# A change to a kernel

A Trainium2 kernel in raw Bass. Each change is traced through the code before it is run; then its result is given, and at the end why.

## The inputs

From the reference program:

~~~python
D_MODEL = 2048
BATCH = 1
SEQ = 512
DEPTH = 2
GRID_W = 64
CTX_LEN = 256
HEAD_DIM = 128
HALF_DIM = HEAD_DIM // 2
AXIS_FREQS = HEAD_DIM // 4
ROPE_THETA = 10000.0
N_HEADS_A = 8
N_KV_A = 2
N_HEADS_B = 8
N_KV_B = 2
G_A = N_HEADS_A // N_KV_A
G_B = N_HEADS_B // N_KV_B
Q_BLOCK = 128
WINDOW = 128
BAND = Q_BLOCK + 2 * WINDOW
ATTN_SCALE = HEAD_DIM ** -0.5
NEG_INF = -1e30
Q_W = (N_HEADS_A + N_HEADS_B) * HEAD_DIM
KV_A_W = N_KV_A * HEAD_DIM
KV_B_W = N_KV_B * HEAD_DIM
KV_W = 2 * KV_A_W + 2 * KV_B_W
ATTN_WIDTH = Q_W
EVEN_IN = Q_W + KV_W + ATTN_WIDTH
POOL_WIDTH = D_MODEL
POOL_SIZES = (2, 4, 8, 16)
N_POOL_GROUPS = len(POOL_SIZES)
POOL_GROUP = POOL_WIDTH // N_POOL_GROUPS
ODD_IN = 2 * POOL_WIDTH
EPS = 1e-6
N_EVEN = (DEPTH + 1) // 2
N_ODD = DEPTH // 2
DEPTH_2 = 1
SB_HEADS = D_MODEL // (2 * HEAD_DIM)
RET_HEADS = D_MODEL // (2 * HEAD_DIM)
SB_WIDTH = SB_HEADS * HEAD_DIM
RET_WIDTH = RET_HEADS * HEAD_DIM
MIX_WIDTH = SB_WIDTH + RET_WIDTH
RET_CHUNK = 128
def setup_inputs(seed=0):
    out = dict(first_inputs(seed))
    for name, value in second_inputs(seed + 1).items():
        if name != "x":
            out[name + "_2"] = value
    return out
def setup_inputs(seed=0):
    import zlib
    import numpy as np
    out = dict(_drawn_inputs(seed))
    spreads = {}
    factors = {'ev_pre_g': 2.772,
     'ev_post_g': 3.002,
     'ev_q_norm': 8.0,
     'ev_k_norm': 8.0,
     'ev_sink': 8.0,
     'od_post_g': 3.659,
     'norm_gain_2': 4.48,
     'sb_q_gain_2': 8.0,
     'sb_k_gain_2': 8.0,
     'ret_norm_gain_2': 8.0}
    for name, (base, spread) in spreads.items():
        noise = np.random.default_rng([zlib.crc32(name.encode()), seed]).standard_normal(out[name].shape)
        drawn = base * np.exp(spread * noise) if base else spread * noise
        out[name] = __import__('jax').numpy.asarray(drawn.astype(out[name].dtype))
    for name, factor in factors.items():
        out[name] = (out[name] * factor).astype(out[name].dtype)
    return out
~~~

## The kernel

This version passes the check below. Parts that the changes do not touch are left out, as marked.

~~~python
from contextlib import ExitStack
import concourse.bass as bass
from concourse import mybir
F32 = mybir.dt.float32
F32R = mybir.dt.float32r
ALU = mybir.AluOpType
ACT = mybir.ActivationFunctionType
AX_X = mybir.AxisListType.X
P = 128
D = 2048
KT = 16
SEQ = 512
CTX = 256
EPS = 1e-6
SCALE = 128.0 ** -0.5
NAT_LOG_EXP = 6
INPUTS = [
    "x", "c", "ctx", "c_ctx", "ev_mod_w", "ev_mod_b", "ev_pre_g", "ev_post_g", "ev_w_in", "ev_q_norm",
    "ev_k_norm", "ev_sink", "ev_w_out", "od_mod_w", "od_mod_b", "od_pre_g", "od_post_g", "od_w_in",
    "od_pool_w", "od_pool_scale", "od_w_out", "c_2", "w_ada_2", "b_ada_2", "norm_gain_2", "w_in_2",
    "sb_q_gain_2", "sb_k_gain_2", "ret_norm_gain_2", "w_out_2",
]
TABLES = ["t_sq", "t_mask", "t_sb", "t_r4", "t_rope_a", "t_rope_b", "t_rcnt", "t_decay"]
class Line:
    def __init__(self, sem):
        self.sem, self.n, self.ops = sem, 0, []
    def do(self, fn, after=(), sig=True):
        if sig:
            self.n += 1
        self.ops.append((fn, [m for m in after if m is not None], self.sem if sig else None, 1))
        return (self.sem, self.n) if sig else None
    def dma(self, out, in_, slot, after=()):
        slot.n += 16
        self.ops.append((lambda e: e.dma_start(out, in_), [m for m in after if m is not None], slot.sem, 16))
        return (slot.sem, slot.n)
    def emit(self, eng):
        seen = {}
        for fn, after, sem, by in self.ops:
            for s, v in after:
                if seen.get(s.name, 0) < v:
                    eng.wait_ge(s, v)
                    seen[s.name] = v
            ins = fn(eng)
            if sem is not None:
                ins.then_inc(sem, by)
class Slot:
    def __init__(self, sem):
        self.sem, self.n = sem, 0
def program(nc, T, out):
    with ExitStack() as ctx:
        build(nc, ctx, T, out)
def build(nc, ctx, T, out):
    base = nc.sbuf_base
    end = nc.sbuf_usable_end
    arena = ctx.enter_context(nc.sbuf_tensor("arena", [P, (end - base) // 4 - 64], F32))
    del arena
    top = [(base + 63) // 64 * 64]
    def place(name, shape, dt, at=None):
        size = 4
        for s in shape[1:]:
            size *= s
        if at is None:
            at = top[0]
            top[0] += (size + 31) // 32 * 32
            assert top[0] <= end - 32, (name, top[0], end)
        return nc.alloc_sbuf_tensor_at(name, list(shape), dt, offset=at), at
    def sem(name):
        return ctx.enter_context(nc.semaphore(name))
    def slot(name):
        return Slot(sem(name))
    HHI, _ = place("HHI", [P, KT, SEQ], F32R)
    HLO, _ = place("HLO", [P, KT, SEQ], F32R)
    Y, y0 = place("Y", [P, KT, SEQ], F32)
    CLO, _ = place("CLO", [P, KT, CTX], F32R, y0)
    NR, NS = 3, 3
    RAW = [place(f"RAW{i}", [P, 4, 256], F32)[0] for i in range(NR)]
    WHI = [place(f"WHI{i}", [P, 4, 256], F32R)[0] for i in range(NS)]
    WLO = [place(f"WLO{i}", [P, 4, 256], F32R)[0] for i in range(NS)]
    MRAW = [place(f"MRAW{i}", [P, 4, 256], F32)[0] for i in range(2)]
    MACC = [place(f"MACC{i}", [P, 256], F32)[0] for i in range(2)]
    SQ2 = [place(f"SQ{i}", [P, SEQ], F32)[0] for i in range(2)]
    TM, _ = place("TM", [P, SEQ], F32)
    TY, _ = place("TY", [P, SEQ], F32)
    TT_, _ = place("TT", [P, SEQ], F32)
    IDN, _ = place("IDN", [P, P], F32)
    ONE, _ = place("ONE", [P, P], F32)
    CS, _ = place("CS", [P, SEQ], F32)
    SN, _ = place("SN", [P, SEQ], F32)
    MK, _ = place("MK", [P, 3, P], F32)
    COL, _ = place("COL", [P, 304], F32)
    MOD, _ = place("MOD", [P, 3, 48], F32)
    MODX, _ = place("MODX", [P, 32], F32)
    SC, _ = place("SC", [P, 48], F32)
    SM, _ = place("SM", [P, 64], F32)
    s0 = top[0]
    room = end - 32 - s0
    def scratch(name, shape, dt, off):
        size = 4
        for s in shape[1:]:
            size *= s
        assert off + size <= room, (name, off, size, room)
        return place(name, shape, dt, s0 + off)[0]
    K1 = 1024
    PR = [scratch(f"PR{i}", [P, P], F32, 46 * K1 - 1536 + i * 512) for i in range(3)]
    XN = [scratch(f"XN{i}", [P, D], F32, 16 * K1 + i * 8 * K1) for i in range(3)]
    CT = scratch("CT", [P, KT, CTX], F32, 0)
    KTA = scratch("KTA", [P, 4, 768], F32, 0)
    VV = scratch("VV", [P, 6, 512], F32, 12 * K1)
    PB = [scratch(f"PB{i}", [P, 768], F32, 24 * K1 + i * 3 * K1) for i in range(2)]
    PT = scratch("PT", [P, 6, SEQ], F32, 30 * K1)
    CHI = scratch("CHI", [P, KT, CTX], F32R, 24 * K1)
    ROW = [scratch(f"ROW{i}", [4, 256], F32, 40 * K1 + i * K1) for i in range(2)]
    SCR = scratch("SCR", [P, KT, 4], F32R, 42 * K1)
    SC4 = scratch("SC4", [P, KT, 4], F32, 42 * K1 + 256)
    SACC = scratch("SACC", [P, SEQ], F32, 44 * K1)
    XR = scratch("XR", [P, KT, SEQ], F32, 0)
    UP = [scratch(f"UP{i}", [P, 4, 544], F32, i * 8704) for i in range(3)]
    PHI = scratch("PHI", [P, 4, SEQ], F32R, 26112)
    PLO = scratch("PLO", [P, 4, SEQ], F32R, 26112 + 8192)
    RC = scratch("RC", [P, SEQ], F32, 26112 + 16384)
# ... lines 121 to 123 left out
    SPH = scratch("SPH", [P, 1280], F32R, 24 * K1)
    SPL = scratch("SPL", [P, 1280], F32R, 29 * K1)
    DK = scratch("DK", [P, SEQ], F32, 24 * K1)
    LS = scratch("LS", [P, SEQ], F32, 34 * K1)
    LSB = scratch("LSB", [P, SEQ], F32, 36 * K1)
    WB = [scratch(f"WB{i}", [P, SEQ], F32, 38 * K1 + i * 2 * K1) for i in range(2)]
    TA = [scratch(f"TA{i}", [P, SEQ], F32, 42 * K1 + i * 2 * K1) for i in range(2)]
    TRIR = scratch("TRIR", [P, P], F32R, 46 * K1)
    ONER = scratch("ONER", [P, P], F32R, 46 * K1 + 512)
    def bank(name, n=512):
        return ctx.enter_context(nc.psum_tensor(name, [P, n], F32))
    G = [[bank("G0"), bank("G1")], [bank("G2"), bank("G3")]]
    S = bank("S", 1024)
    TB = bank("TB")
    OB = bank("OB")
    pe, act, dve, pool, sp = (Line(sem(n)) for n in ("s_pe", "s_act", "s_dve", "s_pool", "s_sp"))
# ... lines 140 to 151 left out
    XS = nc.dram_tensor("x_spill", [P, KT, SEQ], F32)
    XO = [scratch(f"XO{i}", [P, SEQ], F32, 32 * K1 + i * 2 * K1) for i in range(4)]
    ofree = [None] * 4
    def write_out(q, x_free):
        cnt = 0
        for i in range(4):
            bank_, key = ((TB, "tb"), (OB, "ob"))[i % 2]
            for j in range(4):
                k = 4 * q + j
                m = tr(bank_[:, j * P:(j + 1) * P], Y[:, k, i * P:(i + 1) * P], [y_marks[k], tmp[key]], sig=j == 3)
            tmp[key] = (vcopy if i % 2 else acopy)(XO[i][:, :], bank_[:, :], [m, ofree[i]] + x_free)
            ofree[i] = pool.dma(out[0, i * P:(i + 1) * P, 512 * q:512 * q + 512], XO[i][:, :], s_out[i],
                                [tmp[key]])
            yield
    def emit_all():
        with nc.Block() as block:
            @block.sync
            def _(eng):
                sp.emit(eng)
            @block.gpsimd
            def _(eng):
                pool.emit(eng)
                for s in s_out + s_raw + s_mraw:
                    eng.wait_ge(s.sem, s.n)
                eng.wait_ge(s_spill.sem, s_spill.n)
            @block.scalar
            def _(eng):
                act.emit(eng)
            @block.vector
            def _(eng):
                dve.emit(eng)
            @block.tensor
            def _(eng):
                pe.emit(eng)
    def mm(o, l, r, start, stop, after=(), sig=False):
        return pe.do(lambda e: e.matmul(o, l, r, start=start, stop=stop, skip_group_check=True), after, sig)
    def tr(o, i, after=(), sig=False):
        return pe.do(lambda e: e.transpose(o, i, IDN[:, :]), after, sig)
    def af(o, i, f, after=(), bias=0.0, scale=1.0, acc=None):
        if acc is None:
            return act.do(lambda e: e.activation(o, i, f, bias=bias, scale=scale), after)
        return act.do(lambda e: e.activation(o, i, f, bias=bias, scale=scale, accum_out=acc), after)
    def acopy(o, i, after=(), scale=1.0):
        return act.do(lambda e: e.activation(o, i, ACT.Copy, scale=scale), after)
    def tt(o, a, b, op, after=()):
        return dve.do(lambda e: e.tensor_tensor(o, a, b, op), after)
    def ts(o, a, s1, s2, op0, op1, after=()):
        if op1 is None:
            return dve.do(lambda e: e.tensor_scalar(o, a, s1, None, op0), after)
        return dve.do(lambda e: e.tensor_scalar(o, a, s1, s2, op0, op1), after)
    def stt(o, a, s, b, op0, op1, after=()):
        return dve.do(lambda e: e.scalar_tensor_tensor(out=o, in0=a, scalar=s, in1=b, op0=op0, op1=op1), after)
    def vcopy(o, i, after=()):
        return dve.do(lambda e: e.tensor_copy(o, i), after)
    def vset(o, v, after=()):
        return dve.do(lambda e: e.memset(o, v), after)
    def f(t):
        return t.bitcast(F32)
    MUL, ADD, SUB, MAX, MIN = ALU.mult, ALU.add, ALU.subtract, ALU.max, ALU.min
    def weight(w, n0, nk=KT, k0=0):
        return [w[(k0 + c) * P:(k0 + c + 4) * P, n0:n0 + 256].rearrange("(t p) n -> p t n", p=P)
                for c in range(0, nk, 4)]
    def out_units(w):
        a, b = weight(w, 0), weight(w, 256)
        return [a[:3] + b[:3] + a[3:] + b[3:]] + [weight(w, 256 * i) for i in range(2, 8)]
# ... lines 217 to 240 left out
    def load_next():
        i = at["load"]
        if i < len(chunks):
            loaded[i] = sp.dma(RAW[i % NR][:, :, :], chunks[i], s_raw[i % NR], [raw_free[i % NR]])
            at["load"] += 1
    def split_next():
        i = at["split"]
        if i < len(chunks):
            r, s = i % NR, i % NS
            a = acopy(WHI[s][:, :, :], RAW[r][:, :, :], [loaded[i], split_free[s]])
            b = tt(WLO[s][:, :, :], RAW[r][:, :, :], f(WHI[s][:, :, :]), SUB, [a])
            raw_free[r] = b
            split[i] = (a, b)
            at["split"] += 1
            load_next()
    background = []
    def step(gens):
        for g in list(gens):
            try:
                next(g)
            except StopIteration:
                if g in background:
                    background.remove(g)
    def finish(g):
        if g in background:
            for _ in g:
                pass
            background.remove(g)
    bank_free = [[None, None], [None, None]]
    gates = [[], []]
    def gated(pair):
        while gates[pair]:
            finish(gates[pair].pop())
    def unit(work):
        u = at["unit"]
        at["unit"] += 1
        nch = len(units[u])
        at["pair"] += nch // 8 + 1
        done = None
        for c in range(nch):
            i = at["use"]
            at["use"] += 1
            while at["split"] < min(i + NS, len(chunks)) and at["split"] <= i:
                split_next()
            s = i % NS
            after = list(split[i])
            done = work(4 * c, WHI[s], WLO[s], c == 0, c == nch - 1, after)
            split_free[s] = done
            while at["split"] < min(i + NS, len(chunks)):
                split_next()
            step([mods])
        return done
    def gemm(hi, lo, ready, extra=None):
        pair = at["pair"] % 2
        gated(pair)
        banks, free = G[pair], bank_free[pair]
        def work(k0, wh, wl, first, last, after):
            done = None
            for nt in range(2):
                cols = slice(nt * P, nt * P + P)
                for j in range(4):
# ... lines 302 to 310 left out
                    mm(o, a, lo[:, k, :], False, False)
                    done = mm(o, b, hi[:, k, :], False, end, sig=(fin or end) and extra is None)
                    if extra is not None:
                        eo, ehi, elo, eready, efree = extra
                        w = [m for m in eready[k]]
                        if first and j == 0 and nt == 0:
# ... lines 317 to 345 left out
                    if k == 0:
                        w = w + [bank_free[pair][nt]]
                    o = G[pair][nt][:, :]
                    end = k == 15
                    mm(o, wh[:, j, cols], hi[:, k, :], k == 0, False, w)
                    mm(o, wh[:, j, cols], lo[:, k, :], False, False)
                    done = mm(o, wl[:, j, cols], hi[:, k, :], False, end, sig=end or (nt == 1 and j == 3))
                    if end:
                        ends[u].append(done)
                    if j % 2:
                        step(background)
            return done
        unit(work)
        return [((first_pair + u) % 2, G[(first_pair + u) % 2], ends[u]) for u in range(2)]
    def gemm_tok(tiles, outs, frees):
        def work(k0, wh, wl, first, last, after):
            done = None
            for i, (hi, lo, ready) in enumerate(tiles):
                for j in range(4):
                    k = k0 + j
                    w = after + [m for m in ready[k]]
                    begin = first and j == 0 and i % 2 == 0
                    if begin:
                        w = w + [frees[i // 2]]
                    mm(outs(i), hi(k), wh[:, j, :], begin, False, w)
                    mm(outs(i), lo(k), wh[:, j, :], False, False)
                    done = mm(outs(i), hi(k), wl[:, j, :], False, last and j == 3,
                              sig=i == len(tiles) - 1 and j == 3)
                step(background)
            return done
        return unit(work)
    sp.dma(IDN[:, :], T["t_sq"][0], s_cst)
    m_cst = sp.dma(ONE[:, :], T["t_sq"][1], s_cst)
    z0 = vset(PR[1][:, :], 0.0)
    z1 = vset(PR[2][:, :], 0.0)
    def params(pr, r, src, n, after=()):
        return (sp if pr else act).dma(PR[pr][r:r + n, :], src.rearrange("(t p) -> t p", p=P), s_par, after)
    params(0, 0, T["c"][0], 16)
    params(0, 16, T["c_ctx"], 16)
    params(0, 32, T["c_2"][0], 16)
    params(0, 48, T["ev_pre_g"][0], 16)
    params(0, 64, T["ev_post_g"][0], 16)
    params(0, 80, T["od_pre_g"][0], 16)
    params(0, 96, T["od_post_g"][0], 16)
    params(0, 112, T["norm_gain_2"][0], 16)
    params(1, 0, T["od_pool_scale"][0], 16, [z0, z1])
    params(1, 16, T["ret_norm_gain_2"][0], 8)
    params(1, 24, T["ev_q_norm"][0], 1)
    params(1, 25, T["ev_k_norm"][0], 1)
    params(1, 26, T["sb_q_gain_2"][0], 1)
    params(1, 27, T["sb_k_gain_2"][0], 1)
    params(1, 32, T["ev_mod_b"][0], 48)
    params(1, 80, T["od_mod_b"][0], 48)
    params(2, 0, T["b_ada_2"][0], 48)
    sp.dma(SM[0:4, 40:42], T["t_r4"], s_par)
    m_par = act.dma(SM[0:1, 0:8], T["ev_sink"], s_par)
    m_xn = [pool.dma(XN[i][:, :], T["ctx"][0, i * P:(i + 1) * P, :], s_xn[i]) for i in range(2)]
    m_xn.append(pool.dma(XN[2][:, :], T["x"][0, 0:P, :], s_xn[2]))
    m_rope = pool.dma(CS[:, :], T["t_rope_a"][0], s_rope)
    m_rope = pool.dma(SN[:, :], T["t_rope_a"][1], s_rope)
    m_mk = pool.dma(MK[:, 0:2, :], T["t_mask"].rearrange("a p n -> p a n"), s_tri)
    act.do(lambda e: e.add_instruction(mybir.InstLoadActFuncSet(
        act_func_set_id=NAT_LOG_EXP, name=nc.get_next_instruction_name(),
        engine=mybir.EngineType.Activation, ins=[], outs=[])), (), False)
    tr(TB[:, 0:P], PR[0][:, :], [m_cst, m_par])
    tr(TB[:, P:2 * P], PR[1][:, :])
    tr(TB[:, 2 * P:3 * P], PR[2][:, :])
    m_t = mm(TB[:, 384:392], ONE[0:1, :], SM[0:1, 0:8], True, True, sig=True)
    m_col = vcopy(COL[:, :], TB[:, 0:304], [m_t])
    m_snk = ts(SM[:, 8:16], TB[:, 384:392], -1.0, None, MUL, None, [m_t])
    m_snk = ts(SM[:, 16:24], TB[:, 384:392], 1.0, None, MUL, None, [m_snk])
    a1 = af(SC[:, :], COL[:, 0:48], ACT.Abs, [m_col])
    a1 = af(SC[:, :], SC[:, :], ACT.Exp, [a1], scale=-1.0)
    a1 = af(SC[:, :], SC[:, :], ACT.Ln, [a1], bias=1.0)
    d1 = stt(SC[:, :], COL[:, 0:48], 0.0, SC[:, :], MIN, SUB, [a1])
    a1 = af(SC[:, :], SC[:, :], ACT.Exp, [d1])
    m_sc = tt(SC[:, :], COL[:, 0:48], SC[:, :], MUL, [a1])
    scv = SC[:, :].rearrange("p (v k) -> p k v", k=KT)[:, :, 0:2]
    z2 = vset(SC4[:, :, :], 0.0, [m_col])
    z2 = vcopy(SC4[:, :, 0:2], scv, [z2, m_sc])
    a1 = acopy(SCR[:, :, 0:2], scv, [m_sc])
    m_scr4 = tt(SCR[:, :, 2:4], scv, f(SCR[:, :, 0:2]), SUB, [a1, z2])
    tmp = {"sq": [None, None], "chain": None, "tb": m_snk, "ob": None}
    def rstd(n, bank_ap, m_stat, count, extra=()):
        m = ts(TM[:, 0:n], bank_ap, 1.0 / count, EPS, MUL, ADD, [m_stat, tmp["chain"]] + list(extra))
        a = af(TY[:, 0:n], TM[:, 0:n], ACT.Ln, [m])
        a = af(TY[:, 0:n], TY[:, 0:n], ACT.Exp, [a], scale=-0.5)
        b = tt(TT_[:, 0:n], TY[:, 0:n], TY[:, 0:n], MUL, [a])
        b = stt(TT_[:, 0:n], TT_[:, 0:n], -0.5, TM[:, 0:n], MUL, MUL, [b])
        b = stt(TY[:, 0:n], TT_[:, 0:n], 1.5, TY[:, 0:n], ADD, MUL, [b])
        return m, b
    nat = [("c", 0), ("c", 1)] + [("x", i) for i in range(4)]
    xs = {}
    def x_prep():
        ring = [None] * 3
        bank2, key = [TB, OB], ["tb", "ob"]
        cnt = 0
        for n, (what, i) in enumerate(nat):
            r = n % 3
            if n >= 3:
                m_xn.append(pool.dma(XN[r][:, :], T["x"][0, i * P:(i + 1) * P, :], s_xn[r], [ring[r]]))
            for q in range(4):
                b = cnt % 2
                for j in range(4):
                    k = 4 * q + j
                    m = tr(bank2[b][:, j * P:(j + 1) * P], XN[r][:, k * P:(k + 1) * P],
                           [m_xn[n], tmp[key[b]], m_cst], sig=j == 3)
                dst = (CT if what == "c" else Y)[:, 4 * q:4 * q + 4, i * P:(i + 1) * P]
                src = bank2[b][:, :].rearrange("p (j n) -> p j n", j=4)
                if b:
                    tmp["ob"] = vcopy(dst, src, [m])
                else:
                    tmp["tb"] = acopy(dst, src, [m])
                cnt += 1
                if q % 2:
                    yield
            ring[r] = m
        both = [tmp["tb"], tmp["ob"]]
        xs["in"] = [m]
        xs["spill"] = pool.dma(XS.ap(), Y[:, :, :], s_spill, both)
        for name, tiles, n, bank_, key_ in (("x", Y, SEQ, TB, "tb"), ("c", CT, CTX, OB, "ob")):
            m = None
            for k in range(KT):
                m = stat_tile(tiles, n, k, both, bank_, tmp[key_])
                if k % 2:
                    yield
            tmp[key_], y_ = rstd(n, bank_[:, 0:n], m, D)
            yield
            for k in range(KT):
                if name == "x":
                    d = tt(Y[:, k, :], Y[:, k, :], TY[:, 0:n], MUL, [y_, xs["spill"]])
                else:
                    d = tt(CT[:, k, :], CT[:, k, :], TY[:, 0:n], MUL, [y_])
                if k % 2:
                    yield
            tmp["chain"] = d
            xs[name] = d
        yield
    def stat_tile(tiles, n, k, ready, bank, free):
        s = k % 2
        a = af(SQ2[s][:, 0:n], tiles[:, k, 0:n], ACT.Square, list(ready) + [tmp["sq"][s]])
        m = mm(bank[:, 0:n], ONE[:, :], SQ2[s][:, 0:n], k == 0, k == KT - 1, [a, free], sig=True)
        tmp["sq"][s] = m
        return m
    h_ready, hc_ready = [None] * KT, [None] * KT
    def split_tile(k, src, n, gain, shift, hi, lo, after, ready):
        s = k % 2
        d = ts(SQ2[s][:, 0:n], src, gain, shift, MUL, ADD, [tmp["sq"][s]] + list(after))
        a = act.do(lambda e: e.activation(hi, src, ACT.Identity, bias=shift, scale=gain), list(after))
        d = tt(lo, SQ2[s][:, 0:n], f(hi), SUB, [d, a])
        tmp["sq"][s] = d
        ready[k] = [d]
        return d
    ev_mw = T["ev_mod_w"][0]
    rings, rsem, rfree = RAW + MRAW, s_raw + s_mraw, [None] * 5
    order = [nb for i in range(8) for nb in (i, 8 + i)]
    jobs0 = [(nb, c) for nb in order for c in range(4)]
    arrived, parts0, sfree0 = {}, {}, [None] * NS
    rows_free, cols_free, row_m = [None, None], [None, None], {}
    mfree = [None, None]
    def direct(i):
        return i % 2 == 0
    nsplit = [0]
    def mod_load(i):
        if i < len(jobs0):
            nb, c = jobs0[i]
            arrived[i] = sp.dma(rings[i % 5][:, :, :], weight(ev_mw, 256 * nb)[c], rsem[i % 5], [rfree[i % 5]])
    def mod_split(i):
        if i < len(jobs0) and not direct(i):
            r, q = i % 5, nsplit[0] % NS
            nsplit[0] += 1
            a = acopy(WHI[q][:, :, :], rings[r][:, :, :], [arrived[i], sfree0[q]])
            b = tt(WLO[q][:, :, :], rings[r][:, :, :], f(WHI[q][:, :, :]), SUB, [a])
            parts0[i] = (q, b)
            rfree[r] = b
    def mod_cols(n):
        nb, b, a = row_m.pop(n)
        o = G[1][b]
        for nt in range(2):
            m = mm(o[:, 2 * nt:2 * nt + 2], ROW[b][:, nt * P:(nt + 1) * P], SM[0:4, 40:42], nt == 0, nt == 1,
                   [a, cols_free[b], m_par], sig=nt == 1)
        rows_free[b] = m
        v = o[:, 0:4].rearrange("p (n v) -> p v n", v=2)
        d = tt(MOD[:, 0, 2 * nb:2 * nb + 2], v[:, 0, :], COL[:, 160 + 2 * nb:162 + 2 * nb], ADD, [m, m_col])
        d = tt(MODX[:, 2 * nb:2 * nb + 2], v[:, 1, :], COL[:, 160 + 2 * nb:162 + 2 * nb], ADD, [m, d])
        cols_free[b] = d
        if nb >= 8:
            k = 2 * nb - 16
            d = stt(MOD[:, 0, 16 + k:18 + k], MOD[:, 0, 16 + k:18 + k], 1.0, COL[:, 48 + k:50 + k], ADD, MUL, [d])
            d = stt(MODX[:, 16 + k:18 + k], MODX[:, 16 + k:18 + k], 1.0, COL[:, 48 + k:50 + k], ADD, MUL, [d])
            queue.extend([(k, d), (k + 1, d)])
    queue = []
    def h_tile():
        k, d = queue.pop(0)
        m = split_tile(k, Y[:, k, :], SEQ, MOD[:, 0, 16 + k:17 + k], MOD[:, 0, k:k + 1], HHI[:, k, :],
                       HLO[:, k, :], [d, xs["x"]], h_ready)
        split_tile(k, CT[:, k, :], CTX, MODX[:, 16 + k:17 + k], MODX[:, k:k + 1], CHI[:, k, :], CLO[:, k, :],
                   [d, xs["c"], m] + xs["in"], hc_ready)
# ... lines 544 to 549 left out
    for i, (nb, c) in enumerate(jobs0):
# ... lines 551 to 568 left out
        if c == 3:
            a = acopy(ROW[b][:, :], row, [m, rows_free[b]])
            mfree[b] = a
            row_m[n] = (nb, b, a)
        if c == 1 and n > 0:
            mod_cols(n - 1)
        for _ in range(2):
# ... lines 576 to 578 left out
    for _ in prep:
# ... lines 580 to 594 left out
    def mod_stream():
# ... lines 596 to 598 left out
        turn = 0
        for name, w, layer, c0, nb0, nb1, bias in mod_jobs:
            for nb in range(nb0, nb1):
                d = None
                acc = MACC[turn % 2]
                for c in range(4):
# ... lines 605 to 611 left out
                    for j in range(4):
                        col = SC[:, c0 + 4 * c + j:c0 + 4 * c + j + 1]
                        if c == 0 and j == 0:
                            d = ts(acc[:, :], MRAW[r][:, j, :], col, None, MUL, None, [m_l, m_sc, free[turn % 2]])
                        else:
                            d = stt(acc[:, :], MRAW[r][:, j, :], col, acc[:, :], MUL, ADD, [m_l, d])
                    mraw_free[r] = d
                last = (name, nb, layer, bias, acc, d)
                turn += 1
        yield
        yield
        mod_reduce(*last)
        yield
    def mod_reduce(name, nb, layer, bias, acc, d):
        mm(TB[:, 0:1], acc[:, 0:P], ONE[:, 0:1], True, True, [d, tmp["tb"]])
        m = mm(TB[:, 1:2], acc[:, P:2 * P], ONE[:, 0:1], True, True, sig=True)
        v = tt(MOD[:, layer, 2 * nb:2 * nb + 2], TB[:, 0:2], COL[:, bias + 2 * nb:bias + 2 * nb + 2], ADD, [m])
        tmp["tb"] = v
        mod_done[(name, nb)] = v
        return m
# ... lines 632 to 635 left out
    m_hc = hc_ready[KT - 1][0]
    def norm_rope(src, dst, n, gcol, rope, after, fin):
        a = af(SQ2[1][:, 0:n], src, ACT.Square, list(after) + [tmp["sq"][1]])
        yield
        if gcol is not None:
# ... lines 641 to 645 left out
            yield
            d = stt(TM[:, 0:n], src, gcol, TY[:, 0:n], MUL, MUL, [y])
            cur = TM[:, 0:n]
            tmp["chain"] = d
        else:
            tmp["sq"][1] = a
            cur, d = src, a
        if rope:
            h = 64
            cl = cur
            d1 = tt(TT_[h:P, 0:n], cl[0:h, :], SN[0:h, 0:n], MUL, [d, m_rp[0], tmp["chain"]] + list(after))
            d2 = tt(TT_[0:h, 0:n], cl[h:P, :], SN[h:P, 0:n], MUL, [d1])
            d3 = tt(dst, cur, CS[:, 0:n], MUL, [d2])
            d4 = tt(dst, dst, TT_[:, 0:n], ADD, [d3])
        else:
            d4 = vcopy(dst, cur, [d])
        tmp["chain"] = d4
        fin.append(d4)
        yield
    def run(g):
        for _ in g:
            pass
# ... lines 668 to 675 left out
    for side in range(2):
        pair, banks, done = gemm(HHI, HLO, h_ready, (ctx_place, CHI, CLO, hc_ready, tmp["ob"]))
        ev = []
        for nt in range(2):
            kh = 2 * side + nt
            a = acopy(KTA[:, kh, 0:SEQ], banks[nt][:, :], [done[1]] + scr_free)
            bank_free[pair][nt] = a
            a2 = acopy(KTA[:, kh, SEQ:768], ctx_place(nt), [done[1]])
            tmp["ob"] = a2
            ev.append((kh, a, a2))
        parts = []
        for kh, a, a2 in ev:
            if side == 0:
                parts.append(chain([
                    norm_rope(KTA[:, kh, 0:SEQ], KTA[:, kh, 0:SEQ], SEQ, COL[:, 153:154], True, [a], kv_marks),
                    norm_rope(KTA[:, kh, SEQ:768], KTA[:, kh, SEQ:768], CTX, COL[:, 153:154], False, [a2],
                              kv_marks)]))
            else:
                parts.append(norm_rope_copy(norm_rope, KTA, kh, SQ2, tmp, a, kv_marks, vcopy))
        task = chain(parts)
        background.append(task)
        pair = at["pair"] % 2
# ... lines 698 to 701 left out
        for i, b in enumerate([G[pair][0], G[pair][1], OB]):
            a = acopy(VV[:, 2 * i:2 * i + 2, side * 256:side * 256 + 256],
                      b[:, :].rearrange("p (t n) -> p t n", t=2), [done] + scr_free)
            if i < 2:
# ... lines 706 to 712 left out
    def score_rows(h, q, qt, ready):
# ... lines 714 to 724 left out
        else:
# ... lines 726 to 730 left out
            if qt > 0:
                m = tt(S[:, lo_:lo_ + P], S[:, lo_:lo_ + P], MK[:, 0, :], ADD, [m, m_mk])
            if qt < 3:
                m = tt(S[:, 384:512], S[:, 384:512], MK[:, 1, :], ADD, [m, m_mk])
            jobs = [(t0 + j, lo_ + j * P) for j in range(nb)] + [(4, 512), (5, 640)]
        m_q = (pe.sem, pe.n)
        i = 24 + 4 * (buf["nm"] % 4)
        buf["nm"] += 1
        nm, rs = SM[:, i:i + 1], SM[:, i + 1:i + 2]
        src = S[:, lo_:768]
        d = dve.do(lambda e: e.tensor_reduce(nm, src, AX_X, MAX, negate=True), [m])
        if band:
            d = ts(nm, nm, SM[:, h:h + 1], None, MIN, None, [d, m_snk])
# ... lines 744 to 749 left out
        else:
            d = a
        d = dve.do(lambda e: e.reciprocal(rs, rs), [d])
        m_p = ts(PB[b][:, lo_:768], PB[b][:, lo_:768], rs, None, MUL, None, [d])
        return (qt, b, jobs, m_p), m_q
    def spread(qt, b, part, m_p, final, bank, key):
# ... lines 756 to 765 left out
        for x2, j, n in runs:
            dst = PT[:, j:j + n, qt * P:(qt + 1) * P]
            src = bank[:, x2 * P:(x2 + n) * P].rearrange("p (j n) -> p j n", j=n)
            tmp[key] = acopy(dst, src, [mt, buf["pt"], tmp[key]])
        return tmp[key]
    def values(h, last):
        band = h >= 8
        kv = (h // 4) if not band else 2 + (h - 8) // 4
        vcol = slice(kv * P, kv * P + P)
        for n, j in enumerate([4, 5, 0, 1, 2, 3]):
            c = slice(0, 512) if j > 3 or not band else slice(max(0, j - 1) * P, min(4, j + 2) * P)
            m = mm(OB[:, c], VV[:, j, vcol], PT[:, j, c], n == 0, n == 5, last, sig=n == 5)
        buf["pt"] = m
        return m
    def silu_pair(k0, pair, banks, done, after, col=None):
        t = SQ2[0][:, :]
        for nt in range(2):
            k, z, dst = k0 + nt, banks[nt][:, :], Y[:, k0 + nt, :]
            a = af(t, z, ACT.Abs, [done[nt], tmp["sq"][0]])
            a = af(t, t, ACT.Exp, [a], scale=-1.0)
            a = af(t, t, ACT.Ln, [a], bias=1.0)
            d = stt(t, z, 0.0, t, MIN, SUB, [a])
            yield
            yield
            a = af(t, t, ACT.Exp, [d])
            if col is None:
                d = tt(dst, z, t, MUL, [a] + after)
            else:
                d = stt(dst, z, col(k), t, MUL, MUL, [a] + after)
            tmp["sq"][0] = d
            z_marks[k] = bank_free[pair][nt] = d
# ... lines 797 to 799 left out
    def silu(*args):
        g = silu_pair(*args)
        gates[args[1]].append(g)
        background.append(g)
    QR = scratch("QR", [P, 2, SEQ], F32, 42 * K1)
# ... lines 805 to 808 left out
    def pair_task(p, qm):
# ... lines 810 to 821 left out
        def plan(t, fn):
            events.setdefault(t, []).append(fn)
        def rows(t, n):
            i, qt = divmod(n, 4)
            task_rows.append(n)
            (qt, b, jobs, m_p), qr_free[i] = score_rows(2 * p + i, i, qt, ready[i])
            two = len(jobs) > 4
            plan(t + 4, lambda: spread(qt, b, jobs[:4], m_p, not two, TB, "tb"))
            if two:
                plan(t + 5, lambda: spread(qt, b, jobs[4:], m_p, True, OB, "ob"))
            if qt == 3:
                plan(t + 6, lambda: pv(t + 6, 2 * p + i))
        def pv(t, h):
            m = values(h, [tmp["tb"], tmp["ob"]])
            plan(t + 1, lambda: gate_y(h, m))
        def gate_y(h, m):
            tmp["ob"] = tt(Y[:, h, :], OB[:, :], Y[:, h, :], MUL, [m, z_marks[h]])
            y_marks[h] = tmp["ob"]
# ... lines 840 to 842 left out
        while events:
# ... lines 844 to 846 left out
            yield
    m_qs = ts(COL[:, 152:153], COL[:, 152:153], SCALE, None, MUL, None, [m_col])
    task = None
    for p in range(8):
# ... lines 851 to 853 left out
        while task is not None and task in background and len(task_rows) < 8 * p:
            step(background)
        qm = []
        for nt in range(2):
            a = acopy(QR[:, nt, :], banks[nt][:, :], [done[nt], qr_free[nt], m_ctx_read], scale=SCALE if p >= 4 else 1.0)
            bank_free[pair][nt] = a
            qm.append(a)
# ... lines 861 to 864 left out
    def project_out(post, gate, m_gate, x_free):
# ... lines 866 to 868 left out
        def split_y(k):
            a = acopy(HHI[:, k, :], Y[:, k, :], [y_marks[k], m_h_read_[0]])
            d = tt(HLO[:, k, :], Y[:, k, :], f(HHI[:, k, :]), SUB, [a])
            ready[k] = [d]
        def tail():
            for g in list(background):
                finish(g)
            for k in range(12, KT):
                split_y(k)
            free = x_free()
            for q in range(4):
                back.append(pool.dma(XR[:, 4 * q:4 * q + 4, :], XS.ap()[:, 4 * q:4 * q + 4, :], s_back[q], free))
        def evacuate(u, pair, banks, done):
            all_split = ready[-1][0]
            for nt in range(2):
                k = 2 * u + nt
                if post:
                    a2 = af(SQ2[nt][:, :], banks[nt][:, :], ACT.Square, [done[nt], tmp["sq"][nt], *(acc[-1:] if u == 1 else ())])
                    a = act.do(lambda e, k=k, b=banks[nt]: e.activation(Y[:, k, :], b[:, :], ACT.Copy,
                                                                        scale=gate(k)),
                               [done[nt], all_split, m_gate()])
                    bank_free[pair][nt] = a
                    y_marks[k] = a
                    if u < 7:
                        if k == 0:
                            p_ = pool.do(lambda e: e.tensor_copy(SACC[:, :], SQ2[0][:, :]), [a2] + x_free())
                        else:
                            p_ = pool.do(lambda e, nt=nt: e.tensor_tensor(SACC[:, :], SACC[:, :], SQ2[nt][:, :],
                                                                          ADD), [a2, acc[-1]])
                        acc.append(p_)
                        tmp["sq"][nt] = p_
                    else:
                        if nt == 0:
                            mm(OB[:, :], ONE[:, :], SACC[:, :], True, False, [acc[-1], tmp["ob"]])
                        stat.append(mm(OB[:, :], ONE[:, :], SQ2[nt][:, :], False, nt == 1, [a2], sig=True))
                        tmp["sq"][nt] = stat[-1]
                else:
                    d = stt(Y[:, k, :], banks[nt][:, :], gate(k), XR[:, k, :], MUL, ADD,
                            [done[nt], m_gate(), all_split, back_marks[k // 4]])
                    bank_free[pair][nt] = d
# ... lines 909 to 925 left out
    update = []
    def update_x(k0):
            y_ = update[-1]
            for k in (k0, k0 + 1):
                d = tt(Y[:, k, :], Y[:, k, :], TY[:, :], MUL, [y_, y_marks[k]])
                if (k % 8 in (0, 2, 4, 6, 7) or k % 4 == 1) and k < 14:
                    y_marks[k] = pool.do(lambda e, k=k: e.tensor_tensor(Y[:, k, :], Y[:, k, :], XR[:, k, :], ADD),
                                         [d, back_marks[k // 4]])
                else:
                    y_marks[k] = tt(Y[:, k, :], Y[:, k, :], XR[:, k, :], ADD, [d, back_marks[k // 4]])
            tmp["chain"] = d
    m_h_read_ = [m_h_read]
    gcol = {}
    def need_mods(name, nb):
        while (name, nb) not in mod_done:
            next(mods)
        return mod_done[(name, nb)]
# ... lines 943 to 945 left out
    def next_layer(layer, gain, after_x):
        pairs = [SQ2, [TM, TT_]]
        free = [list(tmp["sq"]), [tmp["chain"], tmp["chain"]]]
        for k in range(0, KT, 2):
            s = k // 2 % 2
            a, b = pairs[s]
            for later in ([0, 2] if k == 0 else [k + 2] if k + 2 < KT else []):
                update_x(later)
            marks = y_marks
            a1 = af(a[:, :], Y[:, k, :], ACT.Square, [marks[k], free[s][0]])
            a2 = af(b[:, :], Y[:, k + 1, :], ACT.Square, [marks[k + 1], free[s][1]])
            d = tt(a[:, :], a[:, :], b[:, :], ADD, [a2])
            m_s = mm(OB[:, :], ONE[:, :], a[:, :], k == 0, k == KT - 2, [d, tmp["ob"]], sig=True)
            free[s] = [m_s, m_s]
        tmp["sq"] = [m_s, m_s]
        tmp["chain"] = m_s
        sp_ = pool.dma(XS.ap(), Y[:, :, :], s_spill, y_marks + [(b.sem, b.n) for b in s_back])
        m1, y_ = rstd(SEQ, OB[:, :], m_s, D)
        tmp["ob"] = m1
        g = stt(MOD[:, layer, 16:32], MOD[:, layer, 16:32], 1.0, gain, ADD, MUL, [after_x])
        ready = [None] * KT
        last = []
        def tile(k):
            if k < KT:
                s = k % 2
                d = scaled[k] = stt(SQ2[s][:, :], Y[:, k, :], MOD[:, layer, 16 + k:17 + k], TY[:, :], MUL, MUL,
                                    [y_, g, tmp["sq"][s]])
                rounded[k] = act.do(lambda e: e.activation(HHI[:, k, :], SQ2[s][:, :], ACT.Identity,
                                                           bias=MOD[:, layer, k:k + 1]), [d, m_h_read_[0]])
            if k > 0:
                j = k - 1
                d = stt(HLO[:, j, :], SQ2[j % 2][:, :], MOD[:, layer, j:j + 1], f(HHI[:, j, :]), ADD, SUB,
                        [rounded[j]])
                tmp["sq"][j % 2] = d
                ready[j] = [d]
                m_h[0] = tmp["chain"] = d
        scaled, rounded = {}, {}
        def rest():
            for k in range(9, KT + 1):
                tile(k)
                yield
        for k in range(9):
            tile(k)
        background.append(rest())
        return sp_, ready
    m_h = [None]
    m = need_mods("od", 15)
    m_spill, h_ready = next_layer(1, COL[:, 80:96], m)
    pad = [pool.do(lambda e, i=i: e.memset(UP[i][:, :, :], 0.0), y_marks) for i in range(3)]
    up_free = [None]
    ph_free = [None]
    pooled = [None]
    m_scr = y_marks[KT - 1]
    n_rc = [None]
    def pool_group(g, ev):
        rc = pool.dma(RC[:, :], T["t_rcnt"][g], s_rc, [n_rc[0], m_scr])
        cur = 0
        lo_, hi_ = 1, 544
        d = tt(UP[1][:, :, 1:544], UP[0][:, :, 0:543], UP[0][:, :, 1:544], ADD, ev + [up_free[0]])
        cur = 1
        yield
        sh = 1
        for lv in range(g):
            nxt = 2 if cur == 1 else 1
            a, b = lo_ + sh, hi_ - sh
            d = pool.do(lambda e, n_=nxt, c_=cur, a=a, b=b, sh=sh: e.tensor_tensor(
                UP[n_][:, :, a:b], UP[c_][:, :, a - sh:b - sh], UP[c_][:, :, a + sh:b + sh], ADD), [d])
            lo_, hi_ = a, b
            sh *= 2
            cur = nxt
            yield
        o = 2 if cur == 1 else 1
        dst = UP[o][:, :, 16:528]
        for j in range(4):
            d = tt(dst[:, j, :], UP[cur][:, j, 16:528], RC[:, :], MUL, [d, rc])
        n_rc[0] = d
        d = tt(dst, dst, UP[0][:, :, 16:528], SUB, [d])
        yield
        a = acopy(PHI[:, :, :], dst, [d, ph_free[0]])
        d = tt(PLO[:, :, :], dst, f(PHI[:, :, :]), SUB, [a])
        up_free[0] = d
        pooled[0] = d
        yield
    for g in range(4):
        ev = []
        for u in range(2):
            pair, banks, done = gemm(HHI, HLO, h_ready)
            for nt in range(2):
                a = acopy(UP[0][:, 2 * u + nt, 16:528], banks[nt][:, :], [done[nt], pad[2], up_free[0]])
                bank_free[pair][nt] = a
                ev.append(a)
        task = pool_group(g, [ev[-1]])
        background.append(task)
        for u in range(2):
            pair, banks, done = gemm(HHI, HLO, h_ready)
            silu(4 * g + 2 * u, pair, banks, done, [m_spill, m_h[0]], lambda k: COL[:, 128 + k:129 + k])
        m_h_read_[0] = done[1]
        finish(task)
        for u in range(2):
            pair, banks, done = gemm(PHI, PLO, [[pooled[0]]] * 4)
            for nt in range(2):
                k = 4 * g + 2 * u + nt
                gated(0)
                gated(1)
                d = tt(Y[:, k, :], banks[nt][:, :], Y[:, k, :], MUL, [done[nt], z_marks[k]])
                bank_free[pair][nt] = d
                y_marks[k] = d
        ph_free[0] = done[1]
    m = need_mods("od", 23)
    m_gate1 = tt(MOD[:, 1, 32:48], MOD[:, 1, 32:48], COL[:, 96:112], MUL, [m])
    project_out(True, lambda k: MOD[:, 1, 32 + k:33 + k], lambda: m_gate1, lambda: [ph_free[0], up_free[0]])
    m = need_mods("w2", 15)
    m_spill, h_ready = next_layer(2, COL[:, 112:128], m)
# ... lines 1059 to 1062 left out
    m_scr = y_marks[KT - 1]
    m_sg = ts(COL[:, 154:155], COL[:, 154:155], SCALE, None, MUL, None, [m_col])
    bf = {"q": [m_scr, m_scr], "k": [m_scr, m_scr], "v": [m_scr, m_scr], "ls": [None, None],
          "sp": None, "w": [None, None], "dk": None, "ta": [None, None], "s": [buf["s"], buf["s"]],
          "n": 0, "wn": 0, "sn": 0}
    LS2 = [LS, LSB]
    OFF = {3: 0, 2: 128, 1: 384, 0: 768}
    m_tri = acopy(TRIR[:, :], MK[:, 0, :], [m_tri])
    m_oner = acopy(ONER[:, :], ONE[:, :], [m_scr])
    def stick_z(h, b, i, kt, vm):
        q, k_ = Q2[b][:, i, :], K2[b][:, i, :]
# ... lines 1074 to 1076 left out
        Z = S[:, sb_ * 512 + c0:sb_ * 512 + 512]
        m = mm(Z, k_[:, c0:c0 + P], q[:, c0:SEQ], True, True, [bf["s"][sb_]] + vm, sig=True)
        ls, spt, ta = LS2[sb_][:, c0:SEQ], TA[1][:, c0:SEQ], TA[0][:, c0:SEQ]
        hi, lo = SPH[:, OFF[kt]:OFF[kt] + n], SPL[:, OFF[kt]:OFF[kt] + n]
        a = af(ta, Z, ACT.Abs, [m, bf["ta"][0], m_scr])
        a = af(ta, ta, ACT.Exp, [a], scale=-1.0)
        a = af(ta, ta, ACT.Ln, [a], bias=1.0)
        d2 = stt(spt, Z, 0.0, ta, MAX, ADD, [a, bf["ta"][1], m_zero])
        d3 = tt(TA[1][:, c0:c0 + P], TA[1][:, c0:c0 + P], MK[:, 1, :], MUL, [d2, m_tri])
        ah = acopy(hi, spt, [d3, bf["sp"]])
        d = stt(ls, Z, 0.0, ta, MIN, SUB, [a, bf["ls"][sb_]])
        bf["s"][sb_] = d
        bf["ta"][0] = d
        d4 = tt(LS2[sb_][:, c0:c0 + P], LS2[sb_][:, c0:c0 + P], MK[:, 2, :], ADD, [d])
        d3 = tt(lo, spt, f(hi), SUB, [ah])
        bf["ta"][1] = d3
        stick[kt] = (d3, d4)
    def stick_w(h, b, i, kt):
# ... lines 1095 to 1099 left out
        C = TB[:, c0:SEQ]
# ... lines 1101 to 1106 left out
        if kt == 0:
            bf["sp"] = mc
        d = tt(ls, ls, C, SUB, [mc, d4])
        tmp["tb"] = d
        wi = sb_
        if kt == 3:
            z = vset(WB[wi][:, 0:c0], 0.0, [bf["w"][wi], m_scr])
        else:
            z = None
        a = af(WB[wi][:, c0:SEQ], ls, ACT.Exp, [d, bf["w"][wi], z, m_scr])
        bf["ls"][sb_] = a
        stick[kt] = a
    def stick_v(h, b, i, kt, vmk):
        c0 = 0 if kt == 3 else kt * P
        v = V2[b]
        mo = mm(OB[:, c0:SEQ], v[:, kt, i * P:(i + 1) * P], WB[kt % 2][:, c0:SEQ], kt == 3, kt == 0,
                [stick[kt], tmp["ob"], vmk], sig=True)
        bf["w"][kt % 2] = mo
        if kt == 0:
            readers.append(mo)
            tmp["ob"] = tt(Y[:, h, :], OB[:, :], Y[:, h, :], MUL, [mo, z_marks[h]])
            y_marks[h] = tmp["ob"]
# ... lines 1129 to 1138 left out
        def first(plan):
            t = 0
            for i in range(2):
                for kt in (3, 2, 1, 0):
                    plan(t + 6, lambda i=i, kt=kt: stick_v(2 * p + i, b, i, kt, vmk))
                    plan(t + 4, lambda i=i, kt=kt: stick_w(2 * p + i, b, i, kt))
                    t += 4
            t = 0
            for i in range(2):
                for kt in (3, 2, 1, 0):
                    plan(t, lambda i=i, kt=kt: stick_z(2 * p + i, b, i, kt, f1))
                    t += 4
        yield
        for _ in timed_fwd(first):
            yield
        bf["q"][b] = bf["k"][b] = bf["v"][b] = readers[-1]
    def timed_fwd(first):
        events = {}
        first(lambda t, fn: events.setdefault(t, []).append(fn))
        t = 0
        while events:
            for fn in events.pop(t, []):
                fn()
            t += 1
            yield
    def norm_rope_plain(t, gcol_, after, fin):
        a = af(SQ2[1][:, :], t, ACT.Square, list(after) + [tmp["sq"][1]])
        yield
        yield
# ... lines 1168 to 1171 left out
        yield
        d = stt(t, t, gcol_, TY[:, :], MUL, MUL, [y])
        tmp["chain"] = d
        fin.append(d)
        yield
    def rope_only(t, after, fin):
        h = 64
        d1 = tt(TT_[h:P, :], t[0:h, :], SN[0:h, :], MUL, [tmp["chain"], m_rp[0]] + list(after))
        d2 = tt(TT_[0:h, :], t[h:P, :], SN[h:P, :], MUL, [d1])
        yield
        d3 = tt(t, t, CS[:, :], MUL, [d2])
        d4 = tt(t, t, TT_[:, :], ADD, [d3])
        tmp["chain"] = d4
        fin.append(d4)
        yield
        yield
    def ret_z(h, b, i, kt, vm, dk):
        c0 = kt * P
        sb_ = kt % 2
        Z = S[:, sb_ * 512 + c0:sb_ * 512 + 512]
        m = mm(Z, K2[b][:, i, c0:c0 + P], Q2[b][:, i, c0:SEQ], True, True, [bf["s"][sb_]] + vm, sig=True)
        d = tt(WB[sb_][:, c0:SEQ], Z, DK[:, 0:SEQ - c0], MUL, [m, dk, bf["w"][sb_]])
        bf["s"][sb_] = d
        stick[kt] = d
        if kt == 3:
            bf["dk"] = d
    def ret_v(h, b, i, kt, vmk):
        c0 = kt * P
        mo = mm(OB[:, c0:SEQ], V2[b][:, kt, i * P:(i + 1) * P], WB[kt % 2][:, c0:SEQ], kt == 0, kt == 3,
                [stick[kt], tmp["ob"], vmk], sig=True)
        bf["w"][kt % 2] = mo
        if kt == 3:
            readers.append(mo)
            stick["o"] = acopy(LS[:, :], OB[:, :], [mo, bf["ls"][0]])
            tmp["ob"] = stick["o"]
    def ret_mean():
        m = mm(TB[:, :], ONE[:, :], LS[:, :], True, True, [stick["o"], tmp["tb"]], sig=True)
        d = stt(LS[:, :], TB[:, :], -1.0 / 128, LS[:, :], MUL, ADD, [m])
        tmp["tb"] = d
        stick["c"] = af(SQ2[1][:, :], LS[:, :], ACT.Square, [d, tmp["sq"][1]])
    def ret_norm(h):
        m = mm(TB[:, :], ONE[:, :], SQ2[1][:, :], True, True, [stick["c"], tmp["tb"]], sig=True)
        tmp["sq"][1] = m
        m_, y = rstd(SEQ, TB[:, :], m, 128)
        tmp["tb"] = m_
        d = stt(LS[:, :], LS[:, :], COL[:, 144 + h:145 + h], TY[:, :], MUL, MUL, [y])
        tmp["chain"] = d
        d = tt(Y[:, 8 + h, :], LS[:, :], Y[:, 8 + h, :], MUL, [d, z_marks[8 + h]])
        bf["ls"][0] = d
        y_marks[8 + h] = d
# ... lines 1222 to 1224 left out
        def load(h):
            dks[h] = pool.dma(DK[:, :], T["t_decay"][h], s_dk, [bf["dk"] or readers[-1]])
# ... lines 1227 to 1234 left out
        def first(plan):
            for i in range(2):
                h, t = 2 * p + i, 20 * i
                for kt in range(4):
                    plan(t + 2 * kt + 3, lambda h=h, i=i, kt=kt: ret_v(h, b, i, kt, vmk))
                for kt in range(4):
                    plan(t + 2 * kt, lambda h=h, i=i, kt=kt: ret_z(h, b, i, kt, f1, dks[h]))
                if i == 0:
                    plan(t + 7, lambda h=h: load(h + 1))
                plan(t + 12, ret_mean)
                plan(t + 15, lambda h=h: ret_norm(h))
        for _ in timed_fwd(first):
# ... lines 1247 to 1251 left out
    for n in range(8):
        b = n % 2
        sides = []
        for what, dst in (("q", Q2[b]), ("k", K2[b])):
            pair, banks, done = gemm(HHI, HLO, h_ready)
            ms = []
            for nt in range(2):
                a = acopy(dst[:, nt, :], banks[nt][:, :], [done[nt], bf[what][b]])
                bank_free[pair][nt] = a
                ms.append(a)
# ... lines 1262 to 1284 left out
    emit_all()
def chain(gens):
    for g in gens:
        for _ in g:
            yield
def norm_rope_copy(norm_rope, KTA, kh, SQ2, tmp, a, marks, vcopy):
    for _ in norm_rope(KTA[:, kh, 0:SEQ], KTA[:, kh, 0:SEQ], SEQ, None, True, [a], marks):
        yield
# ... lines 1293 to 1303 left out
    def rope(ang):
        c, s = np.cos(ang).T, np.sin(ang).T
        return np.stack([np.concatenate([c, c]), np.concatenate([s, -s])]).astype(f4)
# ... lines 1307 to 1319 left out
def kernel(**inputs):
# ... lines 1321 to 1326 left out
    for name in INPUTS + TABLES:
        a = np.ascontiguousarray(const[name] if name in const else inputs[name])
        arrays[f"in_{name}"] = a
        T[name] = nc.dram_tensor(f"in_{name}", a.shape, F32, kind="ExternalInput").ap()
    out = nc.dram_tensor("out_x", (1, SEQ, D), F32, kind="ExternalOutput").ap()
# ... lines 1332 to 1335 left out
~~~

## The check

Each version is built for the chip and then run in the instruction-level simulator with its race detector on. The run must end, and the outputs must be finite and agree with the reference within bounds. A version can fail by a data race, a semaphore race, a deadlock, NaN or inf, wrong values, a read of memory that it has not written, or a refusal by the build. The simulator fills memory that was never written with NaN and refuses most reads of bytes that still belong to an earlier tile.

## Change 1, to the kernel above

~~~diff
--- before.py
+++ after.py
@@ -376,6 +376,7 @@
         return unit(work)
     sp.dma(IDN[:, :], T["t_sq"][0], s_cst)
     m_cst = sp.dma(ONE[:, :], T["t_sq"][1], s_cst)
+    m_eps = vset(SM[:, 50:51], EPS)
     z0 = vset(PR[1][:, :], 0.0)
     z1 = vset(PR[2][:, :], 0.0)
     def params(pr, r, src, n, after=()):
@@ -427,10 +428,11 @@
     m_scr4 = tt(SCR[:, :, 2:4], scv, f(SCR[:, :, 0:2]), SUB, [a1, z2])
     tmp = {"sq": [None, None], "chain": None, "tb": m_snk, "ob": None}
     def rstd(n, bank_ap, m_stat, count, extra=()):
-        m = ts(TM[:, 0:n], bank_ap, 1.0 / count, EPS, MUL, ADD, [m_stat, tmp["chain"]] + list(extra))
-        a = af(TY[:, 0:n], TM[:, 0:n], ACT.Ln, [m])
-        a = af(TY[:, 0:n], TY[:, 0:n], ACT.Exp, [a], scale=-0.5)
-        b = tt(TT_[:, 0:n], TY[:, 0:n], TY[:, 0:n], MUL, [a])
+        a = act.do(lambda e: e.activation(TY[:, 0:n], bank_ap, ACT.Ln, bias=SM[:, 50:51], scale=1.0 / count),
+                   [m_stat, tmp["chain"], m_eps] + list(extra))
+        a2 = af(TY[:, 0:n], TY[:, 0:n], ACT.Exp, [a], scale=-0.5)
+        m = ts(TM[:, 0:n], bank_ap, 1.0 / count, EPS, MUL, ADD, [a])
+        b = tt(TT_[:, 0:n], TY[:, 0:n], TY[:, 0:n], MUL, [a2])
         b = stt(TT_[:, 0:n], TT_[:, 0:n], -0.5, TM[:, 0:n], MUL, MUL, [b])
         b = stt(TY[:, 0:n], TT_[:, 0:n], 1.5, TY[:, 0:n], ADD, MUL, [b])
         return m, b
@@ -504,7 +506,7 @@
     rows_free, cols_free, row_m = [None, None], [None, None], {}
     mfree = [None, None]
     def direct(i):
-        return i % 2 == 0
+        return i % 4 != 9
     nsplit = [0]
     def mod_load(i):
         if i < len(jobs0):
@@ -981,10 +983,10 @@
                 m_h[0] = tmp["chain"] = d
         scaled, rounded = {}, {}
         def rest():
-            for k in range(9, KT + 1):
+            for k in range(5, KT + 1):
                 tile(k)
                 yield
-        for k in range(9):
+        for k in range(5):
             tile(k)
         background.append(rest())
         return sp_, ready
@@ -1004,6 +1006,7 @@
         d = tt(UP[1][:, :, 1:544], UP[0][:, :, 0:543], UP[0][:, :, 1:544], ADD, ev + [up_free[0]])
         cur = 1
         yield
+        yield
         sh = 1
         for lv in range(g):
             nxt = 2 if cur == 1 else 1
@@ -1013,16 +1016,22 @@
             lo_, hi_ = a, b
             sh *= 2
             cur = nxt
-            yield
+            for _ in range(4):
+                yield
         o = 2 if cur == 1 else 1
         dst = UP[o][:, :, 16:528]
         for j in range(4):
             d = tt(dst[:, j, :], UP[cur][:, j, 16:528], RC[:, :], MUL, [d, rc])
         n_rc[0] = d
         d = tt(dst, dst, UP[0][:, :, 16:528], SUB, [d])
-        yield
-        a = acopy(PHI[:, :, :], dst, [d, ph_free[0]])
-        d = tt(PLO[:, :, :], dst, f(PHI[:, :, :]), SUB, [a])
+        for _ in range(5):
+            yield
+        for j in range(4):
+            a = acopy(PHI[:, j, :], dst[:, j, :], [d, ph_free[0]])
+            b = tt(PLO[:, j, :], dst[:, j, :], f(PHI[:, j, :]), SUB, [a])
+            if j % 2:
+                yield
+        d = b
         up_free[0] = d
         pooled[0] = d
         yield
~~~

### Trace

1. The hunks in order.
 a. `m_eps = vset(SM[:, 50:51], EPS)`: a new Vector memset, first on that queue, into one column of SM.
 b. `rstd`: Ln now reads the PSUM statistic directly with `bias=SM[:, 50:51]`. The TM tensor_scalar comes after it and waits on `a`. TM, TY, TT_ and banks TB/OB are touched.
 c. `direct(i)` becomes `i % 4 != 9`. It touches the RAW/MRAW rings, WHI/WLO, SCR/SC4 and the row banks.
 d. `rest()` starts at tile 5, and 5 tiles are issued up front instead of 9. SQ2, HHI, HLO and `ready` are touched.
 e. `pool_group`: more yields, and the PHI/PLO split is done per j.

2. Hunk a: does another writer own SM column 50? Printed uses are 0:8 (sink DMA, row 0), 8:24 (`m_snk`), 40:42 (rows 0 to 3, DMA), and nm/rs at `i = 24 + 4 * (buf["nm"] % 4)`, that is 24 to 37. Column 50 is inside [P, 64] and is disjoint from all of them. The memset is fp32 in SBUF, and every partition gets EPS before any reader, since `rstd` waits on `m_eps`. Marks are produced by the Line counter, so one extra increment shifts all later Vector values consistently. The adjacent `z0`, `z1` write PR only.

3. Hunk b, operands. An ACTIVATE computes func(scale*in + bias), and a [128,1] bias pointer is an ordinary form by the Trainium skill's page on ScalarE activation LUTs. The input is fp32 PSUM and the output fp32 SBUF. Ln and Exp are in the set loaded by `NAT_LOG_EXP`. `bank_ap`, `n` and `count` are parameters of one call, so the deferred lambda binds the right ones.

4. Hunk b, PSUM. Do two engines now read one bank at once? ScalarE reads it in `a`, and VectorE reads it in `m` with `[a]`. The reads are ordered, so the bank collision that the skill's PSUM page describes even for two reads does not arise. PE reuses the bank on the returned `m` (`tmp["ob"] = m1`, `tmp["tb"] = m_`). `m` is now the later of the two reads, so both are covered.

5. Hunk b, WAR on TY. Formerly Ln waited on a Vector op, which stood behind every earlier Vector reader of TY. Now it waits on `m_stat` and `tmp["chain"]`. Is every TY reader under the chain?
 - `x_prep`: `d = tt(Y..., TY...)` for 16 tiles, then `tmp["chain"] = d`.
 - `norm_rope`: the stt reading TY is followed by `tmp["chain"] = d`, and later by d4 on the same engine.
 - `norm_rope_plain` and `ret_norm`: the same form.
 - `update_x`: `tmp["chain"] = d` after both reads.
 - `next_layer`: `tmp["chain"] = m_s`, a PE mark. The last m_s (k=14) waits on `d`, which waits on a2, which waits on `marks[15]`. That mark follows the TY read of tile 15, last on the Vector queue. Its value implies the earlier ones.
 - `tile(k)`: scaled[k] reads TY, then the HLO stt of k-1 becomes the chain. Tile 16 closes it.
 All printed readers are covered.

6. Hunk b, TM and TT_. `m` waits on `a`, which itself waited on the chain and `extra`, so the ordering carries over. The stt reading TM waits on `b`, a later Vector count than `m`, hence TM is complete. `b` waits on a2, so the TY squared is the Exp result. Arithmetic: the seed is exp(-0.5 ln(v)), and the Newton step uses TM = v as before. Values are unchanged within rounding.

7. Hunk c. `i % 4` is 0 to 3, never 9, so `direct` is always True. `mod_split` then never acts, `parts0` stays empty and SCR is never a matmul operand. Was a direct chunk already legal at the start? Before, i=0 (c=0) and i=2 (c=2) were direct. Now i=1 and i=3 join, so the chunk with c=3 that feeds `acopy(ROW[b][:, :], row, [m, ...])` is direct. Lines 551 to 568 hold the matmuls and are left out. The direct branch already had to give a mark, because the loader waits on `rfree[i % 5]` for rings that direct chunks used. Whether the group's last mark comes from it is not visible.

8. Hunk c, values. SC4 has columns 0:2 = scv and 2:4 = 0 (`z2`). The ROW product with `SM[0:4, 40:42]` adds the rows belonging to each vector, so a plain fp32 product in rows 0 and 1 with zeros below gives the complete sum. SC4 is wholly written. WHI/WLO are first written later by `split_next`, with `a` then `b`. No earlier user remains, so an absent `sfree0` mark loses nothing. MRAW and RAW handover marks lie in omitted lines but rest on `rfree`, which each direct chunk had to fill.

9. Hunk d: is `ready[k]` ever read while None? `tile(k)` fills `ready[k-1]`. After tiles 0 to 4, ready[0..3] exist, which serves chunk 0 of the first gemm. Chunk 1 needs ready[4..7], that is tiles 5, 6, 7, 8: four steps of the background during chunk 0. Chunk 2 needs tiles 9 to 12, chunk 3 tiles 13 to 16. The requirement is four steps per chunk, with 4 j × 2 nt = 8 inner trips. The neighbouring GEMM's printed line is `if j % 2: step(background)`, which gives exactly four if its `nt` loop has two trips. The step in `gemm` itself is left out. The old version needed tiles 9 to 12 within two chunks, so it proves only two steps per chunk. This is the tightest count of the change and stays open by print.

10. Hunk d, shared buffers. Could `rest` still run while silu or norm_rope uses SQ2? The first gemm needs ready[15], so tile 16 is emitted before its last chunk. The first `silu` comes after several gemms, and norm tasks start after a finished gemm. `tile` binds k and s as locals. `m_h[0]` is read at the silu call, after tile 16. The HHI write keeps `m_h_read_[0]`.

11. Hunk e, the loop. g=0 has no levels. g=3 has three levels, each with 4 yields. `finish(task)` runs before the PHI gemm, so extra yields cannot leave `pooled[0]` stale. Per j, `a` waits on `d` (the full subtraction, not overwritten in the loop) and `ph_free[0]`. `b` subtracts PHI[:, j] after `a`. After j=3, `d = b` is the last Vector count, covering all four PLO tiles and, through each `a`, all PHI tiles and the reads of dst.

12. Hunk e, overlap. The task now lives alongside `silu`, which uses SQ2[0], Y and G banks. `pool_group` uses UP, RC, PHI and PLO. UP[2] ends at 26112, where PHI starts. The next group's UP[0] copies wait on `up_free[0]`, set by the time `finish` ends. The RC reload waits on `n_rc[0]`. This closes.

13. Weighing. The riskiest new access is Ln overwriting TY without first passing the Vector queue, and `tmp["chain"]` closes it in each printed place. Two counts depend on omitted lines: the step rate in `gemm`, where the needed four match the visible `j % 2` pattern, and the direct branch at c=3. No printed line shows a fault. The forecast is that the version passes. The residue is a None in `ready` at build or a missing mark in the direct branch.

Verdict before the run: it passes the check (chance of passing: 82 in 100).

### Result

The version passed the check.

## Why change 1 passed

A near version failed with a data race:

~~~text
PsumBankConflict: PSUM bank conflict (core 0): Activation READ(TB) and the earlier DVE READ(TB) both use PSUM bank 6, partitions 0-31, and nothing orders them: the earlier instruction is DVE instruction #30 and engine Activation is only synchronized with DVE instructions through #25.
Prior Instruction I-4747 : DVE TensorScalarPtr wait:S[s_pe]>=53 out=[dt.float32@TM_68_set:[[512, 128], [1, 512]]] in=[dt.float32@TB_set:[[512, 128], [1, 512]], 0.00048828125, 0.000001] op0=AluOpType.mult reverse0=False op1=AluOpType.add reverse1=False apply_transpose=False is_tensor_scalar_addr=False is_scalar_tensor_tensor=False is_tensor_tensor_scan=False negate_second_output=False  update:S[s_dve]++1
[cut]
~~~

From that version to this one:

~~~diff
--- before.py
+++ after.py
@@ -429,12 +429,12 @@
     tmp = {"sq": [None, None], "chain": None, "tb": m_snk, "ob": None}
     def rstd(n, bank_ap, m_stat, count, extra=()):
-        m = ts(TM[:, 0:n], bank_ap, 1.0 / count, EPS, MUL, ADD, [m_stat, tmp["chain"]] + list(extra))
         a = act.do(lambda e: e.activation(TY[:, 0:n], bank_ap, ACT.Ln, bias=SM[:, 50:51], scale=1.0 / count),
                    [m_stat, tmp["chain"], m_eps] + list(extra))
-        a2 = af(TY[:, 0:n], TY[:, 0:n], ACT.Exp, [a, m], scale=-0.5)
+        a2 = af(TY[:, 0:n], TY[:, 0:n], ACT.Exp, [a], scale=-0.5)
+        m = ts(TM[:, 0:n], bank_ap, 1.0 / count, EPS, MUL, ADD, [a])
         b = tt(TT_[:, 0:n], TY[:, 0:n], TY[:, 0:n], MUL, [a2])
         b = stt(TT_[:, 0:n], TT_[:, 0:n], -0.5, TM[:, 0:n], MUL, MUL, [b])
         b = stt(TY[:, 0:n], TT_[:, 0:n], 1.5, TY[:, 0:n], ADD, MUL, [b])
-        return a, b
+        return m, b
     nat = [("c", 0), ("c", 1)] + [("x", i) for i in range(4)]
     xs = {}
~~~

The change lets ScalarE read the statistic straight from PSUM, while VectorE still reads the same bank for TM. The place that could most easily break is that pair. `m = ts(TM[:, 0:n], bank_ap, 1.0 / count, EPS, MUL, ADD, [a])` waits on the Ln's mark `a`, so the Vector read starts only after the ScalarE read has completed. The returned `m` is then the later of the two reads, and it becomes `tmp["tb"]` or `tmp["ob"]`, on which later users of the bank wait.

In the near version the TM read stood first and waited only on `m_stat` and the chain. The Ln waited on the same marks and `m_eps`, and not on `m`. The message names that pair: the DVE TensorScalarPtr from TB to TM (multiplier 0.00048828125, which is 1/2048) is DVE instruction #30, and Activation was synchronized with DVE only through #25. Its `[a, m]` on the Exp came one instruction too late.

The rule is in the message and in the Trainium skill's PSUM page: two engines on one bank and quadrant collide, reads against reads included.

Ln also overwrites TY earlier than before; `tmp["chain"]` covers TY's former readers in the printed code.

On a chip. No chip run of this version is shown, and a pass in the simulator leaves that open.

The trace in hindsight. The forecast was right. Step 4 decided it: both reads of the bank are ordered by `[a]`, and the later one is returned. Step 9 is false at "it proves only two steps per chunk": the old up-front tiles 0 to 8 gave ready[0..7], so chunk 2 needed tiles 9 to 12 after two chunks, but chunk 3 needed tiles 13 to 16 after one more, and eight steps over three chunks is at least 8/3 per chunk. The new version needs twelve steps over three chunks, four per chunk, as the step says. Steps 7 and 9 rested on left-out lines (the direct branch at c=3, the step rate in `gemm`); the pass settles both for the simulator. Step 5 covers printed TY readers only.

To carry over. When a ScalarE read of a PSUM bank is added beside a VectorE read of it, check that one is ordered after the other (here by a wait on its mark) and that the mark handed to the bank's next user covers both reads.
